# A change to a kernel

A Trainium2 kernel in raw Bass. Each change is traced through the code before it is run; then its result is given, and at the end why.

## The inputs

From the reference program:

~~~python
D_MODEL = 1024
BATCH = 1
SEQ = 256
DEPTH = 2
HEAD_DIM = 64
ATTN_Q_HEADS = 8
ATTN_KV_HEADS = 2
ATTN_GROUP = ATTN_Q_HEADS // ATTN_KV_HEADS
ATTN_WIDTH = ATTN_Q_HEADS * HEAD_DIM
ATTN_KV_WIDTH = ATTN_KV_HEADS * HEAD_DIM
WINDOW = 128
ATTN_BLOCK = 128
RWKV_HEADS = 8
RWKV_WIDTH = RWKV_HEADS * HEAD_DIM
DECAY_LORA = 64
ICLR_LORA = 64
GATE_LORA = 128
RWKV_SIZES = (RWKV_WIDTH, RWKV_WIDTH, RWKV_WIDTH, DECAY_LORA, ICLR_LORA, GATE_LORA)
RWKV_COLS = sum(RWKV_SIZES)
RWKV_LN_EPS = 64e-5
RET_HEADS = 8
RET_WIDTH = RET_HEADS * HEAD_DIM
RET_CHUNK = 128
ROPE_BASE = 10000.0
N_BRANCH = 3
IN_SIZES = (ATTN_WIDTH, ATTN_KV_WIDTH, ATTN_KV_WIDTH, RWKV_COLS,
            RET_WIDTH, RET_WIDTH, RET_WIDTH, RET_WIDTH, N_BRANCH * D_MODEL)
IN_WIDTH = sum(IN_SIZES)
D_FF = -((-8 * D_MODEL) // (3 * 256)) * 256
NORM_EPS = 1e-6
DEPTH_2 = 1
MIX_WIDTH = D_MODEL
MLSTM_WIDTH = MIX_WIDTH // 2
MLSTM_HEADS = 4
MLSTM_HEAD_DIM = MLSTM_WIDTH // MLSTM_HEADS
MLSTM_CHUNK = 128
def setup_inputs(seed=0):
    out = dict(first_inputs(seed))
    for name, value in second_inputs(seed + 1).items():
        if name != "x":
            out[name + "_2"] = value
    return out
def setup_inputs(seed=0):
    import zlib
    import numpy as np
    out = dict(_drawn_inputs(seed))
    spreads = {}
    factors = {'attn_q_norm_g': 8.0,
     'attn_k_norm_g': 8.0,
     'attn_sinks': 29.424,
     'rwkv_w2': 8.0,
     'rwkv_k_k': 7.343,
     'rwkv_k_a': 4.51,
     'rwkv_lnx_g': 4.644,
     'rwkv_lnx_b': 4.991,
     'b_ada_2': 2.696,
     'g_mix_2': 5.49,
     'conv_qk_b_2': 34.292,
     'mlstm_norm_g_2': 8.0,
     'conv_hy_b_2': 3.012,
     'hy_freq_2': 5.851,
     'hyena_norm_g_2': 8.0,
     'g_ffn_2': 5.645,
     'g_final_2': 8.007}
    for name, (base, spread) in spreads.items():
        noise = np.random.default_rng([zlib.crc32(name.encode()), seed]).standard_normal(out[name].shape)
        drawn = base * np.exp(spread * noise) if base else spread * noise
        out[name] = jnp.asarray(drawn.astype(out[name].dtype))
    for name, factor in factors.items():
        out[name] = (out[name] * factor).astype(out[name].dtype)
    return out
~~~

## The kernel

This version passes the check below. Parts that the changes do not touch are left out, as marked.

~~~python
import math
from contextlib import ExitStack
import numpy as np
import concourse.bass as bass
import concourse.mybir as mybir
from concourse.alu_op_type import AluOpType as ALU
F32 = mybir.dt.float32
U32 = mybir.dt.uint32
F32R = mybir.dt.float32r
ACT = mybir.ActivationFunctionType
AX = mybir.AxisListType.X
P = 128
T = 256
TT = T // P
D = 1024
KD = D // P
LAYERS = 2
HD = 64
HEADS = 8
# ... lines 20 to 23 left out
EPS = 1e-6
# ... lines 25 to 29 left out
B_AK, B_AV, B_R, B_K, B_V, B_LORA, B_GD, B_AQ, B_RQ, B_RK, B_RV, B_RG, B_GATE = (
# ... lines 31 to 33 left out
EXPERTS, CAP, F_E = 16, 32, 2048
# ... lines 35 to 39 left out
LAYER_SLOTS, TWO_SLOTS, EXPERT_SLOTS = 45, 12, 12
# ... lines 41 to 66 left out
BASE_LEVEL, LEVELS = 5, 7
BLOCK = 1 << BASE_LEVEL
GROUPS = 2 * TT
SPLIT_A = 8
TILED = list(range(SPLIT_A, N_PROJ // 2))
SPLIT = list(range(SPLIT_A)) + TILED + list(range(S_OUT, LAYER_SLOTS))
PARTS = len(SPLIT) + len(TILED)
FIRST_PARTS = 3
def part_count(l, n, half=1):
    before = sum(2 if m in TILED else 1 for m in SPLIT if m < n)
    return FIRST_PARTS - 1 + PARTS * l + before + (half + 1 if n in TILED else 1)
def low_count(l, n, half=1):
    return part_count(l, n, half) + (half if (l, n) == (0, 1) else l > 0 or n > 1)
C_ID, C_ONES, C_BD, C_PERM, C_DUP, C_COS, C_SIN = 0, 128, 256, 384, 512, 768, 1024
# ... lines 81 to 86 left out
C_N = C_HALF + 2
# ... lines 88 to 92 left out
P2_GMIX, P2_GFFN, P2_GFIN, P2_BIN, P2_BG, P2_CQW, P2_CQB, P2_CHW, P2_CHB, P2_MN, P2_HBIAS, P2_HN, P2_HY = (
# ... lines 94 to 100 left out
def layer_constants():
# ... lines 102 to 106 left out
    half = HD // 2
# ... lines 108 to 117 left out
        at = C_LVL + (n - BASE_LEVEL) * P
# ... lines 119 to 163 left out
    return np.concatenate(parts, axis=1)
def pack_lora(a, l):
    return np.concatenate([np.concatenate([a["rwkv_w2"][l], a["rwkv_a2"][l]], axis=0), a["rwkv_g2"][l]], axis=1)
def pack_second(a):
    rows = lambda v: np.concatenate([v, np.zeros((P - v.shape[0],) + v.shape[1:], v.dtype)], axis=0)
    b = a["b_in_2"][0]
    bias = np.concatenate([b[:2048], b[2064:]])
# ... lines 171 to 175 left out
    return np.concatenate(parts, axis=1)
def build(nc, io):
    ctx = ExitStack()
    with ctx:
# ... lines 180 to 189 left out
        xT = sb("xT", [P, KD, T])
        hT = sb("hT", [P, KD, T])
        con = sb("con", [P, C_N])
        proj = sb("proj", [P, 60, T])
# ... lines 194 to 200 left out
        stat = sb("stat", [P, 68])
        KK_STAT, ATT_STAT, LN_STAT, OC_STAT = stat[:, 0:16], stat[:, 16:36], stat[:, 36:52], stat[:, 52:68]
        cond = sb("cond", [P, KD, 64])
        mod = sb("mod", [P, 48])
        bias = sb("bias", [P, 4])
        PS = ctx.enter_context(nc.psum_tensor("PS", [P, 8, 512], F32))
# ... lines 207 to 218 left out
        def banks(at, n, *dims):
            v = PS[:, at:at + n, :].rearrange("p a b -> p (a b)")
            if dims:
                m = 1
                for d in dims:
                    m *= d
                v = v[:, 0:m]
            if len(dims) == 2:
                v = v.rearrange("p (a b) -> p a b", b=dims[1])
            if len(dims) == 3:
                v = v.rearrange("p (a b c) -> p a b c", b=dims[1], c=dims[2])
            return v
        ident, ones, bd = con[:, C_ID:C_ID + P], con[:, C_ONES:C_ONES + P], con[:, C_BD:C_BD + P]
# ... lines 232 to 241 left out
        GT, Y = w_(7168, HB, T), w_(8192, HB, T)
# ... lines 243 to 329 left out
        wrt = cond.rearrange("p k n -> p (k n)")[:, 264:264 + KD * EXPERTS].rearrange("p (k e) -> p k e", e=EXPERTS)
        p2 = w_(16384, P2_N)
# ... lines 332 to 336 left out
        HYW3, DELTA = w_(8192, 2048), w_(10240, 2048)
        YF = w_(10240, TT, 2, 512)
        TMP = w_(8192, 4, 512)
        WIN = proj[:, 56:60, :].rearrange("p a b -> p (a b)").rearrange("p (a b) -> p a b", b=512)
# ... lines 341 to 347 stand in the diff
        VT2 = proj[:, 48:52, :].rearrange("p a b -> p (a b)").rearrange("p (a b) -> p a b", b=512)
        G4 = proj[:, 52:56, :]
        AA, NM, EMR, ZER = (proj[:, b:b + 2, :] for b in (0, 2, 4, 6))
        ACOL = small[:, 0:16].rearrange("p (d t h) -> p d t h", t=TT, h=H2)
# ... lines 352 to 354 left out
        TOK = proj[:, 0:8, :].rearrange("p a b -> p (a b)").rearrange("p (t d) -> p t d", d=D)
        PICK = cond.rearrange("p k n -> p (k n)")[:, 264:264 + TT * PAIR * CAP].rearrange("p (t s) -> p t s", s=PAIR * CAP)
        GE = proj[:, 24, :]
        ROW = flat(25)
        XS = flat(27).rearrange("p (k s) -> p k s", s=PAIR * CAP)
        HSE, HTE = flat(29), flat(31)
        HE, YE, YE2 = HSE, HSE, HTE
        ZERO = proj[:, 31, 0:P]
        TOKENS = proj[:, 33:41, :]
        AFF = proj[0:EXPERTS, 41, :]
        DIAG = flat(42)
        LOG = proj[:, 44, 0:32].rearrange("p (t e) -> p t e", e=EXPERTS)
        VAL, IDXU, IDXF = proj[0:EXPERTS, 45, 0:32], proj[0:EXPERTS, 45, 32:64], proj[0:EXPERTS, 45, 64:96]
# ... lines 368 to 374 stand in the diff
        SQ1 = proj[:, 50:58, :]
        N_STAT, LOG_SHIFT, TOKEN_SHIFT = stat[:, 8:10], stat[:, 16:16 + EXPERTS], stat[:, 32:40]
        extra_a = proj[:, 8:24, :].rearrange("p a b -> p (a b)")
        extra_b = nc.alloc_sbuf_tensor_at("extra_b", [P, SLOT], F32, offset=place["proj"] + 4 * 49 * T)
        extra_c = proj[:, 33:49, :].rearrange("p a b -> p (a b)")
        extra_halves = (con[:, 256:256 + SLOT // 2], hT[:, :, :].rearrange("p k t -> p (k t)"))
# ... lines 381 to 388 left out
            return place_sems[PLACES[turn(m) % RING_E]]
        def expert_full(pair, m):
            return PLACE_BASE[PLACES[turn(m) % RING_E]] + 16 * (PAIR * EXPERT_SLOTS // RING_E * pair + turn(m) // RING_E + 1)
# ... lines 392 to 412 stand in the diff
        PLACE_BASE = [FULL2 + 32 * 5, FULL2 + 32 * 3, FULL2 + 32 * 4] + [0] * (RING_E - RING)
        def out_place(n):
# ... lines 415 to 420 stand in the diff
            for n in range(TWO_SLOTS):
                if n < RING:
                    sp.wait_ge(block_done, BASE2 - (RING - 1 - n))
                elif n < 8:
                    sp.wait_ge(block_done, BASE2 + 2 * (n - RING + 1))
                else:
                    sp.wait_ge(block_done, BASE2 + 12 + 2 * ((n - 8) // 2))
# ... lines 428 to 431 left out
                else:
                    s, half = out_place(n - 8), n % 2
                    by_rows(io["w_out_2"][0][:, 256 * (n - 8):256 * (n - 7)], s, 256, ring[:, s, 2048 * half:2048 * (half + 1)])
            def expert_load(e, n, m):
# ... lines 436 to 442 left out
                sp.dma_start(expert_slot(m), w.rearrange("(p r) n -> p (r n)", r=rows)).then_inc(place_full(m), 16)
# ... lines 444 to 460 left out
            sp.wait_ge(yt_ready, 4)
            for n in (2, 3, 4):
                first_load(n)
            sp.wait_ge(r_ss, 2)
            first_load(5)
            sp.wait_ge(block_done, BASE2 + 18)
            first_load(6)
            sp.wait_ge(block_done, BASE2 + 20)
            first_load(7)
            w = first_down(2).rearrange("(p h r) n -> h p (r n)", h=2, r=2)
            for half, dst in enumerate(extra_halves):
                sp.dma_start(dst, w[half]).then_inc(con_loaded, 16)
            sp.wait_ge(ix_ready, 1)
            sp.dma_start(extra_c, first_down(3).rearrange(whole, r=4)).then_inc(extra_c_full, 16)
            for m in range(EXPERT_SLOTS, PAIR * EXPERT_SLOTS):
                earlier = m - RING_E - EXTRAS if m < RING_E + EXPERT_SLOTS else m - RING_E
                sp.wait_ge(expert_slots, EXPERT_SLOTS + earlier + 1)
                sp.sem_inc(slot_freed, 1)
                expert_load(m // EXPERT_SLOTS, m % EXPERT_SLOTS, m)
            with sp.Fori(1, EXPERTS // PAIR - 1) as pair:
                for m in range(PAIR * EXPERT_SLOTS):
                    sp.wait_ge(expert_slots, PAIR * EXPERT_SLOTS * pair + EXPERT_SLOTS + m - RING_E + 1)
                    sp.sem_inc(slot_freed, 1)
                    expert_load(PAIR * pair + m // EXPERT_SLOTS, m % EXPERT_SLOTS, m)
            for m in range(PAIR * EXPERT_SLOTS):
                sp.wait_ge(expert_slots, EXPERT_SLOTS * (EXPERTS - PAIR) + EXPERT_SLOTS + m - RING_E + 1)
                sp.sem_inc(slot_freed, 1)
                e, n = EXPERTS - PAIR + m // EXPERT_SLOTS, m % EXPERT_SLOTS
                if e == EXPERTS - 1 and n >= 10:
# ... lines 490 to 501 stand in the diff
            nt = nc.tensor
            def token_sums(bank, x, lo=0, hi=2, last=2):
                for t in range(TT):
                    for k in range(lo, hi):
                        mm = nt.matmul(PS[:, bank + t, 0:1], x[:, k, P * t:P * (t + 1)], ones[:, 0:1], start=(k == 0), stop=(k == last - 1))
                return mm
            def token_rows(bank):
                for t in range(TT):
                    mm = nt.transpose(PS[:, bank, T + P * t:T + P * (t + 1)], N_STAT[:, t:t + 1].broadcast_to([P, P]), ident)
                mm.then_inc(ss2, 1)
# ... lines 512 to 524 left out
            def product(q, weight, moving, kn, n_blocks=2, m=P, scaled=None):
                if q >= 2:
                    if q - 2 < 16:
                        pe.wait_ge(act2, q - 1)
                    else:
                        pe.wait_ge(dve2, q - 17)
# ... lines 531 to 536 left out
            def project(lo, hi, scaled=None):
                for q in range(lo, hi):
                    n, half = q // 2, q % 2
# ... lines 540 to 623 left out
            def hyena():
                for o in range(2):
# ... lines 626 to 660 left out
                    for half in range(2):
                        back(half, 2, 4)
                        back(half + 2, 2, 4).then_inc(yt_ready, 1)
# ... lines 664 to 673 left out
            def out():
# ... lines 675 to 677 left out
                pe.wait_ge(act2, 16)
# ... lines 679 to 683 left out
                    out_part(16, 0, k, k + 1)
                out_part(16, 1, 0, KD).then_inc(block_done, 1)
                out_part(17, 0, 4, KD)
                out_part(17, 1, 0, KD).then_inc(block_done, 1)
# ... lines 688 to 699 stand in the diff
                    for t in range(TT):
                        mm = nt.matmul(PS[:, 2 + t, 0:EXPERTS], TOKENS[:, k, P * t:P * (t + 1)], wrt[:, k, :], start=(k == 0), stop=(k == KD - 1))
                mm.then_inc(rt_logit, 1)
                pe.wait_ge(sq2, 3)
                token_sums(6, SQ_ROUTE).then_inc(ss2, 1)
                def turned_tokens(lo, hi):
                    for i in range(lo, hi):
                        t, g = i // 2, i % 2
                        for b in range(4):
                            mm = nt.transpose(PS[:, 4 + i, P * b:P * (b + 1)], TOKENS[:, 4 * g + b, P * t:P * (t + 1)], ident)
                        mm.then_inc(tok2, 1)
                turned_tokens(0, 2)
                pe.wait_ge(rt_prob, 1)
                for t in range(TT):
                    mm = nt.transpose(PS[0:EXPERTS, 3, P * t:P * (t + 1)], LOG[:, t, :], ident)
# ... lines 715 to 726 stand in the diff
                mm.then_inc(ix_ready, 1)
            def gather(first):
                for k in range(KD):
                    for t in range(TT):
                        if first and k == 0:
                            pe.wait_ge(pick_ready, t + 1)
                        mm = nt.matmul(PS[:, 2, PAIR * CAP * k:PAIR * CAP * (k + 1)], TOK[:, t, 2 * P * (k // 2) + k % 2:2 * P * (k // 2 + 1):2],
                                       PICK[:, t, :], start=(t == 0), stop=(t == TT - 1))
                mm.then_inc(xs_psum, 1)
            def hidden(x, pair, m, n=None):
# ... lines 737 to 743 left out
                mm.then_inc(expert_slots, 1)
# ... lines 745 to 750 left out
            def down_products(d, w):
# ... lines 752 to 755 left out
                mm.then_inc(expert_slots, 1)
# ... lines 757 to 759 left out
            def down_extras():
                pe.wait_ge(extra_a_full, 16)
                down_products(0, lambda c: extra_a[:, c:c + 512])
                pe.wait_ge(extra_b_full, 16)
# ... lines 764 to 766 left out
                pe.wait_ge(extra_c_full, 16)
                down_products(3, lambda c: extra_c[:, c:c + 512])
            def down_half(pair, m, dh):
                w = expert_slot(m)
                pe.wait_ge(place_full(m), expert_full(pair, m) + 16)
                for d in range(2, 4):
                    for c in range(4):
                        at = 512 * (4 * (d - 2) + c)
# ... lines 775 to 785 stand in the diff
            def rest(e, pair, par):
# ... lines 787 to 793 stand in the diff
                for n in range(8):
                    hidden(staged(par), pair, EXPERT_SLOTS * par + n)
                turned(e)
                if par:
                    pe.wait_ge(pick_ready, pair + 4)
                    gather(False)
                rest(e, pair, par)
            def first_expert():
                gather(True)
                pe.wait_ge(ix_out, 1)
                pe.wait_ge(xs_out, 1)
                for n in range(8):
                    if n == 4:
                        pe.wait_ge(pick_ready, 3)
                    hidden(staged(0), 0, first_slot(n), n)
# ... lines 809 to 815 stand in the diff
                    hidden(staged(1), pair, EXPERT_SLOTS + n)
                turned(e)
                for n in (8, 9):
# ... lines 819 to 838 stand in the diff
                with pe.Fori(1, EXPERTS // PAIR - 1) as pair:
                    for par in range(PAIR):
                        expert(PAIR * pair + par, pair, par)
                expert(EXPERTS - 2, EXPERTS // PAIR - 1, 0)
                last_expert()
            pe.wait_ge(sq2, 1)
            token_sums(2, SQ1[:, 0:8:7, :]).then_inc(ss2, 1)
            pe.wait_ge(sq2, 2)
            token_rows(2)
# ... lines 848 to 850 left out
            out()
            pe.sem_inc(expert_slots, EXPERT_SLOTS)
            route()
            experts()
# ... lines 855 to 862 stand in the diff
                    act.wait_ge(h2_scaled, k + 1)
                    na.activation(hT[:, k, :], hT[:, k, :], ACT.Identity, bias=mod[:, k:k + 1]).then_inc(h2_ready, 1)
            def four_roots(n):
                act.wait_ge(r_ss, n)
                na.activation(G_STAT, PS[:, 2, 0:4 * TT], ACT.Sqrt, bias=epsc, scale=1.0 / P).then_inc(r_std, 1)
            def filter_loads():
                act.dma_start(HYW3[0:64, :], io["hy_w3_2"][0]).then_inc(two_loaded, 16)
                act.dma_start(DELTA, io["hy_deltas_2"].partition_broadcast(P).rearrange("p o n -> p (o n)")).then_inc(two_loaded, 16)
            def proj_out(lo, hi):
                for q in range(lo, hi):
                    act.wait_ge(block_done, BASE2 + q + 1)
                    at = IN2_BLOCKS[q // 2]
                    for b in range(2):
                        if at is None:
                            n = 2 * (q % 2) + b
                            ins = na.activation(G4[0:H2, n, :], PS[0:H2, q % 2, T * b:T * (b + 1)], ACT.Identity,
                                                bias=p2[0:H2, P2_BG + n:P2_BG + n + 1])
                        else:
                            n = at + 2 * (q % 2) + b
                            ins = na.activation(proj[:, n, :], PS[:, q % 2, T * b:T * (b + 1)], ACT.Sigmoid if at == 12 else ACT.Identity,
                                                bias=p2[:, P2_BIN + n:P2_BIN + n + 1])
                    ins.then_inc(act2, 1)
            def filter_windows(lo, hi):
                for i in range(lo, hi):
# ... lines 887 to 889 left out
                    na.activation(WIN[:, i % 2, :], DELTA[:, 512 * c:512 * (c + 1)], ACT.Exp, scale=c3[:, D_NT - D_WORK + t:D_NT - D_WORK + t + 1]).then_inc(f_win, 1)
# ... lines 891 to 924 left out
            na.activation(small[:, 0:16], PS[:, 5, 0:16], ACT.Copy).then_inc(m_out, 1)
            for h in range(H2):
                act.wait_ge(m_em, h + 1)
                na.activation(EMS.rearrange("p a b -> p (a b)"), PS[:, 4, :], ACT.Copy).then_inc(m_emo, 1)
# ... lines 929 to 931 left out
            for o in range(2):
                for t in range(TT):
                    act.wait_ge(z_tr, 2 * o + t + 1)
                    na.activation(ZTOK[:, t, :], PS[:, 6 + t if o else (7, 0)[t], :], ACT.Copy).then_inc(z_out, 1)
                if o == 0:
                    act.wait_ge(m_h, H2)
                    na.activation(E2F, HS2, ACT.Square).then_inc(r_sq, 1)
# ... lines 939 to 941 left out
            na.activation(TOKEN_SHIFT.rearrange("p (n a) -> p a n", a=2),
                          PS[:, 5, EXPERTS:EXPERTS + KD].rearrange("p (a n) -> p a n", a=2), ACT.Copy)
            for k in range(KD):
                act.wait_ge(dve2, k // 2 + 1)
                na.activation(TOKENS[:, k, :], xT[:, k, :], ACT.Identity, scale=gs2[:, k:k + 1]).then_inc(h2_ready, 1)
            root(2)
            na.activation(bias[:, 3:4], onec, ACT.Exp)
            act.wait_ge(rt_max, 1)
            na.activation(LOG, LOG, ACT.Exp).then_inc(rt_exp, 1)
            for i in range(4):
# ... lines 952 to 957 stand in the diff
                act.wait_ge(expert_slots, EXPERT_SLOTS * e + EXPERT_SLOTS + 4)
                na.activation(HSE, PS[:, 2, :], ACT.Silu).then_inc(hs_ready, 1)
# ... lines 960 to 973 stand in the diff
            def link(ins):
                count[0] += 1
                ins.then_inc(vec2, 1)
                dve.wait_ge(vec2, count[0])
            def add_squares(sq, n):
                x, part = slice(2 * n, 2 * n + 2), slice(2, 4) if n else slice(0, 2)
                link(nv.tensor_tensor(sq[:, part, :], xT[:, x, :], xT[:, x, :], ALU.mult))
                if n:
# ... lines 982 to 984 left out
                    else:
                        ins.then_inc(sq2, 1)
            def token_roots(n):
                dve.wait_ge(std2, n)
                return nv.reciprocal(N_STAT, N_STAT)
# ... lines 990 to 1085 left out
            def group_norm(n, x, gain, at, gate):
                dve.wait_ge(r_wide, n)
                wide = banks((4, 6)[n - 1], 2, 4, T)
# ... lines 1089 to 1128 left out
            def residual(n, signal, gate, bank):
                for b in range(2):
                    k = 2 * n + b
                    ins = nv.scalar_tensor_tensor(xT[:, k, :], PS[:, bank, T * b:T * (b + 1)], mod[:, gate + k:gate + k + 1], xT[:, k, :],
                                                  ALU.mult, ALU.add)
                ins.then_inc(signal, 1)
            def route():
                m, s = ST4[:, 0:TT], ST4[:, TT:2 * TT]
                wide = lambda a: a.unsqueeze(2).broadcast_to([P, TT, EXPERTS])
# ... lines 1138 to 1145 left out
                dve.wait_ge(rt_exp, 1)
                link(nv.tensor_reduce(s, LOG, AX, ALU.add))
                link(nv.reciprocal(s, s))
                nv.tensor_tensor(LOG, LOG, wide(s), ALU.mult).then_inc(rt_prob, 1)
                dve.wait_ge(rt_tr, 1)
                link(nv.tensor_copy(AFF, PS[0:EXPERTS, 3, 0:T]))
                groups = CAP // 8
                for g in range(groups):
# ... lines 1154 to 1159 left out
                    if g == groups - 2:
                        ins.then_inc(topk_done, 1)
                        dve.wait_ge(topk_done, 1)
# ... lines 1163 to 1165 left out
                eye = ident[0:EXPERTS, 0:EXPERTS].unsqueeze(2).broadcast_to([EXPERTS, EXPERTS, CAP])
                nv.tensor_tensor(DIAG[0:EXPERTS, :].rearrange("p (e s) -> p e s", s=CAP), eye,
                                 IDXF.unsqueeze(1).broadcast_to([EXPERTS, EXPERTS, CAP]), ALU.mult).then_inc(diag_ready, 1)
                for a, src in enumerate((IDXF, VAL)):
                    ins = nv.tensor_copy(REP[:, a, :, :], src.unsqueeze(1).broadcast_to([EXPERTS, 4, CAP]))
                ins.then_inc(topk_done, 1)
                dve.wait_ge(row_ready, 1)
                for t in range(TT):
                    picked(t, PS[:, 3, 0:PAIR * CAP]).then_inc(pick_ready, 1)
# ... lines 1175 to 1188 stand in the diff
                    ins.then_inc(pick_ready, 1)
                def stage(pair):
                    dve.wait_ge(xs_psum, pair + 1)
                    nv.tensor_tensor(XS, banks(2, 1, KD, PAIR * CAP), TOKEN_SHIFT.unsqueeze(2).broadcast_to([P, KD, PAIR * CAP]), ALU.add)\
                        .then_inc(xs_out, 1)
                def gates(e):
                    dve.wait_ge(scattered, e + 1)
                    at = bass.ts(e, 1)
                    nv.tensor_scalar(GE, iota, IG[:, 0, at], IG[:, 1, at], ALU.is_equal, ALU.mult).then_inc(ge_ready, 1)
# ... lines 1198 to 1207 stand in the diff
                pick(1)
                gates(0)
                outputs(0)
                gates(1)
                stage(1)
                outputs(1)
                with dve.Fori(1, EXPERTS // PAIR - 1) as pair:
# ... lines 1215 to 1218 left out
                    stage(pair + 1)
                    outputs(PAIR * pair + 1)
                last = EXPERTS - 1
                gates(last - 1)
# ... lines 1223 to 1235 stand in the diff
            link(nv.scalar_tensor_tensor(gs2, mod[:, 32:40], 1.0, p2[:, P2_GFFN:P2_GFFN + KD], ALU.add, ALU.mult))
            token_roots(1).then_inc(sq2, 1)
            dve.wait_ge(ss2, 2)
            for k in range(KD):
                nv.scalar_tensor_tensor(hT[:, k, :], xT[:, k, :], gs1[:, k:k + 1], PS[:, 2, T:2 * T], ALU.mult, ALU.mult).then_inc(h2_scaled, 1)
# ... lines 1241 to 1243 left out
            for n in range(4):
                dve.wait_ge(block_done, BASE2 + 16 + n + 1)
                residual(n, dve2, 16, OUT_BANK[n])
                dve.wait_ge(dve2, n + 1)
# ... lines 1248 to 1259 stand in the diff
            def load(slot, pieces):
                for dst, src in pieces:
                    sp.dma_start(dst, src).then_inc(ring_full[slot], 16)
            def by_rows(w, slot, cols, place=None):
                place = ring[:, slot, :] if place is None else place
# ... lines 1265 to 1269 left out
            for l in range(LAYERS):
                for n in range(LAYER_SLOTS):
                    if n >= RING:
                        sp.wait_ge(block_done, START + LAYER_BLOCKS * l + SLOT_DONE[n - RING])
                    else:
                        sp.wait_ge(block_done, START + LAYER_BLOCKS * l - (RING - 1 - n))
                    sp.sem_inc(slot_freed, 1)
# ... lines 1277 to 1279 left out
                    elif l + n == 0:
                        v = io["w_in"][0][:, IN_ORDER[0]:IN_ORDER[0] + 512].rearrange("(k p) n -> p k n", p=P)
                        r = ring[:, 0, :].rearrange("p (k n) -> p k n", n=512)
                        sp.dma_start(r[:, :, 0:256], v[:, :, 0:256]).then_inc(two_loaded, 16)
                        load(s, [(r[:, k:k + 4, 256:512], v[:, k:k + 4, 256:512]) for k in (0, 4)])
                    elif n < N_PROJ // 2:
                        by_rows(io["w_in"][l][:, IN_ORDER[n]:IN_ORDER[n] + 512], s, 512)
                        if (l, n) == (0, 1):
                            sp.dma_start(con[:, C_BD:], io["constants"][:, C_BD:]).then_inc(con_loaded, 16)
# ... lines 1289 to 1329 left out
        def _(pe):
# ... lines 1331 to 1560 left out
            def rwkv_levels(l):
# ... lines 1562 to 1564 left out
                for lev in range(BASE_LEVEL, LEVELS):
                    last = lev == LEVELS - 1
# ... lines 1567 to 1717 left out
            def mix(l, br, lo, hi):
                src, at, ready = ((proj, B_AQ, oa_out), (Y, 0, ob_ready), (proj, B_RQ, oc_ready))[br]
# ... lines 1720 to 1810 left out
        def _(act):
# ... lines 1812 to 1852 left out
            def lora_outputs():
                for n, (dst, col) in enumerate(((X1, PL_W0), (AT, PL_A0))):
                    act.wait_ge(lora_done, n + 1)
                    for b in range(HB):
                        na.activation(dst[:, b, :], PS[:, 2 + 2 * n + b // 2, T * (b % 2):T * (b % 2 + 1)], ACT.Sigmoid,
                                      bias=par[:, col + b:col + b + 1]).then_inc(lora_out, 1)
# ... lines 1859 to 2027 left out
        def _(dve):
            nv = nc.vector
            count = [0]
            def link(ins):
                count[0] += 1
                ins.then_inc(vec_order, 1)
                dve.wait_ge(vec_order, count[0])
# ... lines 2035 to 2150 left out
            def diagonal_blocks(lo, hi):
                dve.wait_ge(l_taken, GROUPS)
                for n in range(lo, hi):
                    c = slice(BLOCK * n, BLOCK * (n + 1))
                    src = LM[c, :, c].rearrange("p u c -> p c u").unsqueeze(2).broadcast_to([BLOCK, BLOCK, 2, TT * HEADS])
# ... lines 2156 to 2235 left out
            def attention(l):
# ... lines 2237 to 2269 left out
                for rnd, (t, heads) in enumerate(ROUNDS):
                    n, w = len(heads), P * (t + 1)
                    s = SCO.rearrange("p (a b) -> p a b", b=w)
                    wide = lambda a: a[:, 0:n].unsqueeze(2).broadcast_to([P, n, w])
# ... lines 2274 to 2362 left out
            def residual(l, q0, n, blocks, next_slots, m, gain):
                for i in range(n):
                    dve.wait_ge(block_done, done(l, q0 + i))
                    x = xT[:, blocks * i:blocks * (i + 1), :]
                    nv.tensor_tensor(x, x, banks(bank(l, q0 + i), 1, blocks, T), ALU.add).then_inc(dve_taken, 1)
                    dve.wait_ge(dve_taken, taken_at(l, q0 + i))
                    if gain is not None:
                        for k in range(blocks * i, blocks * (i + 1)):
                            unscaled_high(m, k, gain)
                        if blocks == 2 or i % 2:
                            square(blocks * i // 2)
                        for k in range(blocks * i, blocks * (i + 1)):
                            unscaled_low(m, k, gain)
                    elif i in (1, 3, 5):
                        pair = slice(i - 1, i + 1)
                        link(nv.tensor_tensor(SQ1[:, pair, :], xT[:, pair, :], xT[:, pair, :], ALU.mult))
                        if i > 1:
                            link(nv.tensor_tensor(SQ1[:, 0:2, :], SQ1[:, 0:2, :], SQ1[:, pair, :], ALU.add))
                    elif i == 6:
                        link(nv.tensor_tensor(SQ1[:, 6, :], xT[:, 6, :], xT[:, 6, :], ALU.mult))
                        link(nv.tensor_tensor(SQ1[:, 0, :], SQ1[:, 0, :], SQ1[:, 1, :], ALU.add))
                        link(nv.tensor_tensor(SQ1[:, 0, :], SQ1[:, 0, :], SQ1[:, 6, :], ALU.add))
                    if i in next_slots:
                        low_weights(*next_slots[i])
# ... lines 2387 to 2473 left out
def kernel(**inputs):
# ... lines 2475 to 2490 left out
    arrays["constants_2"] = second_constants()
    nc = bacc.Bacc("TRN2", target_bir_lowering=False, num_devices=1, dynamic_dma_scratch_size=1024)
    io = {}
# ... lines 2494 to 2500 stand in the diff
~~~

## The check

Each version is built for the chip and then run in the instruction-level simulator with its race detector on. The run must end, and the outputs must be finite and agree with the reference within bounds. A version can fail by a data race, a semaphore race, a deadlock, NaN or inf, wrong values, a read of memory that it has not written, or a refusal by the build. The simulator fills memory that was never written with NaN and refuses most reads of bytes that still belong to an earlier tile.

## Change 1, to the kernel above

~~~diff
--- before.py
+++ after.py
@@ -341,7 +341,6 @@
         ZTOK = WIN
         YT_BANK = [6, 0, 7, 1]
         OUT_BANK = [3, 1, 0, 1]
-        OUT_ENDS = [3, 5, 7]
         E2, EMS, NUM = w_(0, 2, TT, T), w_(1024, 2, T), w_(1536, 2, T)
         HS2 = w_(2048, H2, T)
         LF, BB = (tri[:, n * 512:(n + 1) * 512].rearrange("p (a b) -> p a b", b=T) for n in range(2))
@@ -368,7 +367,11 @@
         REP = proj[0:EXPERTS, 46, :].rearrange("p (a r s) -> p a r s", r=4, s=CAP)
         IG = small[:, 32:64].rearrange("p (a e) -> p a e", e=EXPERTS)
         ST4 = stat[:, 40:40 + 2 * TT]
-        SQ_ROUTE, SQ2 = proj[:, 24:28, :], proj[:, 0:8, :]
+        SQ_ROUTE = proj[:, 24:28, :]
+        GATE_ROW, GAIN_ROW = (xT[:, 4 * n:4 * n + 4, :].rearrange("p k t -> p (k t)") for n in range(2))
+        OUT = hT[:, :, :].rearrange("p k t -> p (k t)").rearrange("p (t h n) -> p t h n", t=TT, h=2)
+        SQUARES = proj[:, 0:8, :].rearrange("p a b -> p (a b)").rearrange("p (h t n) -> p h t n", h=2, t=TT)
+        PARTS = stat[:, 44:48].rearrange("p (h t) -> p h t", t=TT)
         E2F = w_(0, 4, T)
         G_STAT = stat[:, 0:4 * TT]
         more_slots = w_(0, 4, SLOT)
@@ -392,21 +395,21 @@
         def first_slot(m):
             return m + EXTRAS if m < EXTRA else m
         names2 = """two_loaded f_hid f_arg f_sin f_abs f_win f_h f_filt f_sum kf_ready kf_out
-            sq2 ss2 std2 h2_ready act2 dve2 conv_ready conv_act gate_rows ln_rows rows_ready em_rows
+            sq2 ss2 std2 h2_ready out_ready act2 dve2 conv_ready conv_act gate_rows ln_rows rows_ready em_rows
             m_tr m_out m_s m_em m_emo m_arg m_exp m_w m_num m_h
             z_tr z_out u2_ready yf_ready yt_ready z_ready2 r_sq r_ss r_std r_rs r_wide cat_ready
-            tok2 tok2_out tok2_low rt_logit rt_max rt_exp rt_prob rt_tr topk_done ix_ready ix_out diag_ready row_ready pick_ready xs_psum xs_out
+            tok2 tok2_out far_ready rt_logit rt_max rt_exp rt_prob rt_tr topk_done ix_ready ix_out diag_ready row_ready pick_ready xs_psum xs_out
             expert_slots xs_staged ge_ready hs_ready he_ready ht_ready ht_out ye_ready scattered
-            moe_sum vec2 out_done place6 place7 h2_scaled z_conv ye_last extra_a_full extra_b_full extra_c_full""".split()
+            vec2 out_done place6 place7 h2_scaled z_conv extra_a_full extra_b_full extra_c_full rows_made rows_taken part_sums""".split()
         again = list(L.values())
         S = {n: again[i - 1] if 0 < i <= len(again) else sem(n) for i, n in enumerate(names2)}
         (two_loaded, f_hid, f_arg, f_sin, f_abs, f_win, f_h, f_filt, f_sum, kf_ready, kf_out,
-         sq2, ss2, std2, h2_ready, act2, dve2, conv_ready, conv_act, gate_rows, ln_rows, rows_ready, em_rows,
+         sq2, ss2, std2, h2_ready, out_ready, act2, dve2, conv_ready, conv_act, gate_rows, ln_rows, rows_ready, em_rows,
          m_tr, m_out, m_s, m_em, m_emo, m_arg, m_exp, m_w, m_num, m_h,
          z_tr, z_out, u2_ready, yf_ready, yt_ready, z_ready2, r_sq, r_ss, r_std, r_rs, r_wide, cat_ready,
-         tok2, tok2_out, tok2_low, rt_logit, rt_max, rt_exp, rt_prob, rt_tr, topk_done, ix_ready, ix_out, diag_ready, row_ready, pick_ready, xs_psum, xs_out,
+         tok2, tok2_out, far_ready, rt_logit, rt_max, rt_exp, rt_prob, rt_tr, topk_done, ix_ready, ix_out, diag_ready, row_ready, pick_ready, xs_psum, xs_out,
          expert_slots, xs_staged, ge_ready, hs_ready, he_ready, ht_ready, ht_out, ye_ready, scattered,
-         moe_sum, vec2, out_done, place6, place7, h2_scaled, z_conv, ye_last, extra_a_full, extra_b_full, extra_c_full) = (S[n] for n in names2)
+         vec2, out_done, place6, place7, h2_scaled, z_conv, extra_a_full, extra_b_full, extra_c_full, rows_made, rows_taken, part_sums) = (S[n] for n in names2)
         BASE2 = START + LAYERS * LAYER_BLOCKS
         FULL2 = 32 * LAYERS * LAYER_SLOTS // RING
         place_sems = ring_full + [place6, place7]
@@ -415,6 +418,7 @@
             return (2, 2, 0, 0)[n]
         def out_full(n):
             return FULL2 + 32 * (4, 4, 5, 5)[n]
+        YB = [6, 7, 0, 1]
         IN2_ORDER = [(0, 512), (512, 512), (2048, 16), (1024, 512), (2064, 512), (2576, 512), (3088, 512), (1536, 512)]
         IN2_BLOCKS = [0, 4, None, 8, 16, 20, 24, 12]
         def second_sync(sp, load, by_rows):
@@ -490,12 +494,11 @@
                     expert_half(e, n - 10, m)
                 else:
                     expert_load(e, n, m)
-            y = io["yT"].rearrange("(k p) t -> p k t", p=P)
-            for n, last in enumerate(OUT_ENDS):
-                k = slice(OUT_ENDS[n - 1] + 1 if n else 0, last + 1)
-                sp.wait_ge(h2_ready, 2 * KD + 1 + n)
-                sp.dma_start(y[:, k, :], hT[:, k, :]).then_inc(out_done, 16)
-            sp.wait_ge(out_done, 16 * len(OUT_ENDS))
+            for t in range(TT):
+                sp.wait_ge(out_ready, t + 1)
+                sp.wait_ge(far_ready, t + 1)
+                sp.dma_start(io["y"][P * t:P * (t + 1), :], OUT[:, t, :, :].rearrange("p h n -> p (h n)")).then_inc(out_done, 16)
+            sp.wait_ge(out_done, 16 * TT)
         def second_pool(pool):
             pool.wait_ge(layer_go, LAYERS)
         def second_tensor(pe):
@@ -688,12 +691,17 @@
                 for n in (2, 3):
                     out_loaded(n)
                     product(16 + n, lambda b, k: weight(n, b, k), lambda k: hT[:, k, :], KD)
-            YB = [6, 7, 0, 1]
-            def zero_banks(chosen):
-                for b in chosen:
-                    for t in range(TT):
-                        mm = nt.matmul(PS[:, b, T * t:T * (t + 1)], ZERO, con[:, 0:T], start=True, stop=False, skip_group_check=True)
+            def residual_banks(chosen):
+                for i in chosen:
+                    t, half = i // 2, i % 2
+                    for b in range(4):
+                        mm = nt.matmul(PS[:, YB[i], P * b:P * (b + 1)], xT[:, 4 * half + b, P * t:P * (t + 1)], ident,
+                                       start=(b == 0), stop=False, skip_group_check=True)
                 return mm
+            def broad_rows(column):
+                for k in range(KD):
+                    mm = nt.transpose(PS[:, 4 + k // 4, P * (k % 4):P * (k % 4 + 1)], column(k).broadcast_to([P, P]), ident)
+                mm.then_inc(rows_made, 1)
             def route():
                 for k in range(KD):
                     pe.wait_ge(h2_ready, KD + k + 1)
@@ -715,12 +723,16 @@
                 mm.then_inc(rt_tr, 1)
                 turned_tokens(2, 4)
                 pe.wait_ge(dve2, 4)
-                zero_banks(YB[2:4])
+                residual_banks((2, 3))
                 pe.wait_ge(tok2_out, 4)
-                zero_banks(YB[0:2]).then_inc(scattered, 1)
+                residual_banks((0, 1)).then_inc(scattered, 1)
+                broad_rows(lambda k: mod[:, 40 + k:41 + k])
+                pe.wait_ge(rows_taken, 1)
+                broad_rows(lambda k: p2[:, P2_GFIN + k:P2_GFIN + k + 1])
                 pe.wait_ge(diag_ready, 1)
                 nt.matmul(PS[:, 3, :], ones[0:EXPERTS, :], DIAG[0:EXPERTS, :], start=True, stop=True).then_inc(row_ready, 1)
                 pe.wait_ge(topk_done, 2)
+                pe.wait_ge(rows_taken, 2)
                 for a in range(2):
                     mm = nt.matmul(PS[:, 4, EXPERTS * a:EXPERTS * (a + 1)], REP[:, a, :, :].rearrange("p a b -> p (a b)"),
                                    ident[0:EXPERTS, 0:EXPERTS], start=True, stop=True)
@@ -775,11 +787,13 @@
                         mm = nt.matmul(PS[32 * c:32 * c + 32, 5 - dh, :], HTE[:, P * c + 32 * d:P * c + 32 * (d + 1)],
                                        w[:, at:at + 512], start=False, stop=(d == 3))
                 mm.then_inc(expert_slots, 1)
-            def scatter(lo, hi):
-                for b in range(lo, hi):
-                    src = (YE, YE2)[b // 4]
-                    mm = nt.matmul(PS[:, YB[b // 2], T * (b % 2):T * (b % 2 + 1)], src[:, P * (b % 4):P * (b % 4 + 1)], GE,
-                                   start=False, stop=False, skip_group_check=True)
+            def scatter(half, t):
+                return nt.matmul(PS[:, YB[2 * t + half], :], GE[:, P * t:P * (t + 1)], (YE, YE2)[half],
+                                 start=False, stop=False, skip_group_check=True)
+            def scatter_all():
+                for half in range(2):
+                    for t in range(TT):
+                        mm = scatter(half, t)
                 mm.then_inc(scattered, 1)
             def staged(par):
                 return lambda k: XS[:, k, CAP * par:CAP * (par + 1)]
@@ -787,7 +801,7 @@
                 for n in range(8, EXPERT_SLOTS):
                     down(pair, EXPERT_SLOTS * par + n)
                 pe.wait_ge(ye_ready, 2 * e + 2)
-                scatter(0, KD)
+                scatter_all()
             def expert(e, pair, par):
                 if par == 0:
                     pe.wait_ge(xs_out, pair + 1)
@@ -809,7 +823,7 @@
                 turned(0)
                 down_extras()
                 pe.wait_ge(ye_ready, 2)
-                scatter(0, KD)
+                scatter_all()
             def last_expert():
                 e, pair = EXPERTS - 1, EXPERTS // PAIR - 1
                 for n in range(8):
@@ -819,20 +833,12 @@
                     down(pair, EXPERT_SLOTS + n)
                 down_half(pair, EXPERT_SLOTS + 10, 0)
                 pe.wait_ge(ye_ready, 2 * e + 1)
-                scatter(0, 2)
-                pe.wait_ge(sq2, 4)
-                token_sums(2, SQ2, 0, 2, KD)
+                for t in range(TT):
+                    scatter(0, t).then_inc(scattered, 1)
                 down_half(pair, EXPERT_SLOTS + 11, 1)
-                scatter(2, 4)
-                pe.wait_ge(ye_last, 1)
-                scatter(4, 6)
-                scatter(6, 8)
-                for n in range(1, 4):
-                    pe.wait_ge(sq2, 4 + n)
-                    mm = token_sums(2, SQ2, 2 * n, 2 * n + 2, KD)
-                mm.then_inc(ss2, 1)
-                pe.wait_ge(sq2, 8)
-                token_rows(4)
+                pe.wait_ge(ye_ready, 2 * e + 2)
+                for t in range(TT):
+                    scatter(1, t).then_inc(scattered, 1)
             def experts():
                 first_expert()
                 expert(1, 0, 1)
@@ -855,8 +861,8 @@
         def second_scalar(act):
             na = nc.scalar
             def root(n):
-                act.wait_ge(ss2, (1, 3, 4)[n - 1])
-                at = (2, 6, 2)[n - 1]
+                act.wait_ge(ss2, (1, 3)[n - 1])
+                at = (2, 6)[n - 1]
                 na.activation(N_STAT, PS[:, at:at + TT, 0], ACT.Sqrt, bias=epsc, scale=1.0 / D).then_inc(std2, 1)
             def shifted():
                 for k in range(KD):
@@ -952,6 +958,9 @@
                 t, g = i // 2, i % 2
                 act.wait_ge(tok2, i + 1)
                 na.activation(TOK[:, t, 512 * g:512 * (g + 1)], PS[:, 4 + i, :], ACT.Identity, scale=N_STAT[:, t:t + 1]).then_inc(tok2_out, 1)
+            for row in (GATE_ROW, GAIN_ROW):
+                act.wait_ge(rows_made, 1 if row is GATE_ROW else 2)
+                na.activation(row, banks(4, 2, 1024), ACT.Copy).then_inc(rows_taken, 1)
             act.wait_ge(ix_ready, 1)
             na.activation(IG.rearrange("p a b -> p (a b)"), PS[:, 4, 0:32], ACT.Copy).then_inc(ix_out, 1)
             with act.Fori(0, EXPERTS) as e:
@@ -960,14 +969,17 @@
                 act.wait_ge(ht_ready, e + 1)
                 na.activation(HTE, PS[:, 4, :], ACT.Copy).then_inc(ht_out, 1)
             na.activation(bias[:, 3:4], onec, ACT.Sqrt)
-            for n in range(4):
-                x = slice(2 * n, 2 * n + 2)
-                act.wait_ge(moe_sum, n + 1)
-                na.activation(SQ2[:, x, :], xT[:, x, :], ACT.Square).then_inc(sq2, 1)
-                if n == 0:
-                    act.wait_ge(expert_slots, EXPERT_SLOTS * (EXPERTS + 1))
-                    na.activation(YE2, PS[:, 4, :], ACT.Copy).then_inc(ye_last, 1)
-            root(3)
+            for half in range(2):
+                for t in range(TT):
+                    act.wait_ge(scattered, EXPERTS + 2 * half + t + 1)
+                    na.activation(SQUARES[:, half, t, :], PS[:, YB[2 * t + half], :], ACT.Square, accum_out=PARTS[:, half, t:t + 1]).then_inc(part_sums, 1)
+            for t in range(TT):
+                act.wait_ge(sq2, 4)
+                act.wait_ge(part_sums, 3 + t)
+                na.activation(N_STAT[:, t:t + 1], PARTS[:, 1, t:t + 1], ACT.Sqrt, bias=PARTS[:, 0, t:t + 1], scale=1.0 / D).then_inc(std2, 1)
+            for t in range(TT):
+                act.wait_ge(sq2, 5 + t)
+                na.activation(OUT[:, t, 0, :], OUT[:, t, 0, :], ACT.Identity, scale=N_STAT[:, t:t + 1]).then_inc(out_ready, 1)
         def second_vector(dve):
             nv = nc.vector
             count = [0]
@@ -1175,14 +1187,9 @@
                 nv.tensor_copy(ROW, PS[:, 3, :]).then_inc(pick_ready, 1)
             def picked(t, slots):
                 return nv.tensor_scalar(PICK[:, t, :], slots, c3[:, D_TOK - D_WORK + t:D_TOK - D_WORK + t + 1], None, ALU.is_equal)
-            def gained(lo, hi):
-                for k in range(lo, hi):
-                    if k % 2 == 0:
-                        dve.wait_ge(moe_sum, k // 2 + 1)
-                    ins = nv.tensor_scalar(hT[:, k, :], xT[:, k, :], p2[:, P2_GFIN + k:P2_GFIN + k + 1], None, ALU.mult)
-                link(ins)
             def experts():
                 iota = c3[:, 0:T]
+                dve.wait_ge(rows_taken, 2)
                 def pick(pair):
                     for t in range(TT):
                         ins = picked(t, ROW[:, bass.ts(pair, PAIR * CAP)])
@@ -1198,10 +1205,12 @@
                     dve.wait_ge(expert_slots, EXPERT_SLOTS * e + EXPERT_SLOTS + 8)
                     dve.wait_ge(hs_ready, e + 1)
                     nv.tensor_tensor(HE, HSE, PS[:, 3, :], ALU.mult).then_inc(he_ready, 1)
+                def gated(half):
+                    nv.tensor_tensor((YE, YE2)[half], PS[:, 5 - half, :], GATE_ROW[:, 512 * half:512 * (half + 1)], ALU.mult).then_inc(ye_ready, 1)
                 def outputs(e):
                     dve.wait_ge(expert_slots, EXPERT_SLOTS * e + 2 * EXPERT_SLOTS)
-                    nv.tensor_copy(YE, PS[:, 5, :]).then_inc(ye_ready, 1)
-                    nv.tensor_copy(YE2, PS[:, 4, :]).then_inc(ye_ready, 1)
+                    gated(0)
+                    gated(1)
                 dve.wait_ge(ix_out, 1)
                 stage(0)
                 dve.wait_ge(pick_ready, 3)
@@ -1223,13 +1232,20 @@
                 outputs(last - 1)
                 gates(last)
                 dve.wait_ge(expert_slots, EXPERT_SLOTS * last + 2 * EXPERT_SLOTS - 1)
-                nv.tensor_copy(YE, PS[:, 5, :]).then_inc(ye_ready, 1)
-                for n, b in enumerate((6, 7, 0, 1)):
-                    dve.wait_ge(scattered, EXPERTS + n + 1)
-                    residual(n, moe_sum, 40, b)
-                    if n == 0:
-                        gained(0, 2)
-                gained(2, KD)
+                gated(0)
+                for t in range(TT):
+                    dve.wait_ge(scattered, EXPERTS + t + 1)
+                    dve.wait_ge(part_sums, t + 1)
+                    nv.tensor_tensor(OUT[:, t, 0, :], PS[:, YB[2 * t], :], GAIN_ROW[:, 0:512], ALU.mult)
+                nv.tensor_scalar(PARTS[:, 0, :], PARTS[:, 0, :], 1.0 / D, EPS, ALU.mult, ALU.add).then_inc(sq2, 1)
+                dve.wait_ge(expert_slots, EXPERT_SLOTS * last + 2 * EXPERT_SLOTS)
+                gated(1)
+                for t in range(TT):
+                    dve.wait_ge(std2, 2 + t + 1)
+                    nv.reciprocal(N_STAT[:, t:t + 1], N_STAT[:, t:t + 1]).then_inc(sq2, 1)
+                    dve.wait_ge(sq2, 5 + t)
+                    nv.scalar_tensor_tensor(OUT[:, t, 1, :], PS[:, YB[2 * t + 1], :], N_STAT[:, t:t + 1], GAIN_ROW[:, 512:1024], ALU.mult, ALU.mult)\
+                        .then_inc(far_ready, 1)
             nv.tensor_tensor(SQ1[:, 7, :], xT[:, 7, :], xT[:, 7, :], ALU.mult).then_inc(sq2, 1)
             dve.wait_ge(two_loaded, 2 * 16)
             link(nv.scalar_tensor_tensor(gs1, mod[:, 8:16], 1.0, p2[:, P2_GMIX:P2_GMIX + KD], ALU.add, ALU.mult))
@@ -1248,12 +1264,6 @@
                 add_squares(SQ_ROUTE, n)
             route()
             experts()
-            token_roots(3).then_inc(sq2, 1)
-            dve.wait_ge(ss2, 5)
-            for n, last in enumerate(OUT_ENDS):
-                k = slice(OUT_ENDS[n - 1] + 1 if n else 0, last + 1)
-                wide = PS[:, 4, T:2 * T].unsqueeze(1).broadcast_to([P, k.stop - k.start, T])
-                nv.tensor_tensor(hT[:, k, :], hT[:, k, :], wide, ALU.mult).then_inc(h2_ready, 1)
         block = ctx.enter_context(nc.Block())
         @block.sync
         def _(sp):
@@ -2494,7 +2504,7 @@
     for n, v in arrays.items():
         v = arrays[n] = np.ascontiguousarray(v)
         io[n] = nc.dram_tensor(f"in_{n}", v.shape, mybir.dt.from_np(v.dtype), kind="ExternalInput").ap()
-    io["yT"] = nc.dram_tensor("out_yT", (D, T), F32, kind="ExternalOutput").ap()
+    io["y"] = nc.dram_tensor("out_y", (T, D), F32, kind="ExternalOutput").ap()
     build(nc, io)
     r = run_bass_kernel_spmd(nc, [{f"in_{n}": v for n, v in arrays.items()}], core_ids=[0])
-    return np.ascontiguousarray(r.results[0]["out_yT"].T)[None]
+    return np.ascontiguousarray(r.results[0]["out_y"])[None]
~~~

### Trace

1. Hunks in order.
 - `OUT_ENDS` goes. New views: `GATE_ROW`, `GAIN_ROW` (xT), `OUT` (hT), `SQUARES` (proj 0:8), `PARTS` (stat 44:48).
 - Names: `out_ready`, `far_ready`, `rows_made`, `rows_taken`, `part_sums` added; `tok2_low`, `moe_sum`, `ye_last` removed.
 - `YB` is hoisted.
 - SP stores two token blocks of `y`.
 - PE: `residual_banks` (banks 6, 7, 0, 1), `broad_rows` (banks 4, 5), transposed `scatter`, new `last_expert` end.
 - ACT: row copies, squares with `accum_out`, roots, final scale.
 - DVE: `gated`, new ending; old norm tail removed.
 - Output is `y` (T, D).

2. Views. `GATE_ROW` is xT blocks 0..3 flattened, 4*256 = 1024 columns; `GAIN_ROW` is blocks 4..7. `OUT` covers 8*256 = 2048 = 2*2*512. `SQUARES` has the same size. `PARTS` takes stat 44..47; `ST4` ends at 43, `TOKEN_SHIFT` at 39, `N_STAT` is 8..9. No overlap. Does local `PARTS` break `part_count`? That function is at module level and reads the global; inner uses in left-out lines cannot be judged.

3. Name lists. The string and the tuple match one by one: `h2_ready out_ready act2`, `tok2_out far_ready rt_logit`, `scattered vec2 out_done`, and the tail `rows_made rows_taken part_sums`. Five in, three out, so two more semaphores at most. Aliases onto layer semaphores shift; the clearing lines are left out.

4. `residual_banks`. For i=2: t=1, half=0, bank `YB[2]`=0; lhsT `xT[:, b, 128:256]`, moving `ident`, so out[token, d] = x. Does a second group wipe the first? Only b=0 has start. It clears the bank's bits; b=1..3 find their columns clear and overwrite, setting bits, as the Trainium skill's PSUM page describes for groups with disjoint columns. All 512 columns and 128 partitions end set, so `scatter` with `start=False` adds everywhere. Banks 0 and 1 follow `pe.wait_ge(dve2, 4)`, which covers the last DVE residual (reads and xT writes). Banks 6 and 7 follow `tok2_out` 4.

5. `broad_rows`. Transposing a broadcast column gives out[i, j] = column[j]; k=0..3 fill bank 4, 4..7 bank 5, column 128k+p being feature 128k+p. Banks 4 and 5 held turned tokens, released by `tok2_out` 4. The second call waits `rows_taken` 1; the index matmuls into bank 4 wait `rows_taken` 2. ACT copies with `banks(4, 2, 1024)` after `rows_made` 1 and 2. `mod` has 48 columns, so 40..47 fit; `P2_GFIN` was read at the end by the removed `gained`, and `more_slots` ends at 16384 where p2 starts.

6. May ACT overwrite xT then? Its readers are `residual_banks` (PE, issued before the increment; matmuls complete in program order), ACT's own `TOKENS` products, and DVE's residual and `add_squares`. The DVE reads precede the sq2 increment to 3, which PE takes at `pe.wait_ge(sq2, 3)` before any `rows_made`. No later xT reader is printed. The old end readers, `residual(n, moe_sum...)`, the Square and `gained`, are all removed. Closed.

7. Cycle in routing? ACT reaches the copies after its four `tok2` waits; all four turned tokens precede `broad_rows` on PE. DVE waits `rows_taken` only in `experts`, after `route`, so `diag_ready` and `topk_done` still arrive. No cycle.

8. Scatter counts. `residual_banks` gives scattered 1, expert e's `scatter_all` gives e+2, so after expert 14 it is 16. `gates(15)` waits 16. In `last_expert` the increments are 17 (bank 6), 18 (bank 0), 19 (bank 7), 20 (bank 1). ACT waits 16+2*half+t+1: 17, 18, 19, 20 for banks 6, 0, 7, 1. They agree.
 lhsT `GE[:, P*t:...]` is [128, 128] and moving YE [128, 512]: one bank. The sum runs over the same 128 partitions as before, with YE columns as features. The gate now multiplies YE per column, which commutes with the sum.

9. `gated`: one PSUM and one SBUF input, legal on DVE. YE is HSE, YE2 is HTE. `outputs(e)` waits for 12e+24, when all down products have read HTE. For e=15, `gated(0)` waits 203, reads bank 5 and writes HSE; PE's `down_half(..., 1)`, which writes bank 4 and reads HTE, comes after PE's wait for ye_ready 31, which `gated(0)` raises. `gated(1)` waits 204. ye_ready becomes 31 = 2e+1, then 32 = 2e+2, matching PE.
 GE is ready as `gates` precedes `gated` on DVE.

10. The end, by bank. Bank 6: ACT squares after 17, part_sums 1; DVE then reads it after `part_sums` t+1. Bank 0 likewise at 18 and 2. Could ACT and DVE meet in a bank? DVE takes each near bank only after its square; far banks 7 and 1 only after `std2` 3 and 4, which follow part_sums 3 and 4. PE is done with each bank by the matching `scattered`. No collision.

11. Statistics. Part sums come as h0t0=1, h0t1=2, h1t0=3, h1t1=4. DVE scales `PARTS[:, 0, :]` after 2: sum/D + EPS, sq2 4. Is 4 right? Printed increments are SQ1, `token_roots(1)`, route squares: 3, agreeing with the waits of 3 and the old wait of 4. ACT waits sq2 4 and part_sums 3+t; root of far/D + near, std2 3 and 4 after two earlier roots. Reciprocals give sq2 5 and 6. DVE waits on its own 5+t before using `N_STAT` as scalar, so the stale-scalar hazard on the Trainium skill's VectorE page is closed.
 `accum_out` overwriting rather than adding: ScalarE's tables page says the accumulator output sums along the free dimension; its carry across instructions is not stated, and nothing printed contradicts a fresh sum per instruction.

12. ACT's `OUT[:, t, 0, :]` scale reads DVE's product. Those products carry no increment, but the later DVE instruction that raises sq2 to 4 follows on DVE's FIFO, and ACT waits 5+t besides. DVE writes the far half, distinct bytes. `SQUARES` covers TOK, whose last gather precedes expert 15's scatter. hT's expert weights were read by `down_extras` in expert 0.

13. Store. SP waits `out_ready` t+1 (ACT) and `far_ready` t+1 (DVE), each raised by one engine in t order. Row t*128+p gets 1024 contiguous columns in feature order; the host no longer transposes. `out_done` 32 ends it.
 Last cycle check: DVE's wait for 17 needs ye_ready 31, already given; PE's wait for 32 needs `gated(1)`, which needs expert slots 204, raised by PE beforehand. It drains.

14. No fault follows from the printed lines. The riskiest new access is ACT writing the gate row over xT; `pe.wait_ge(sq2, 3)` followed by `mm.then_inc(rows_made, 1)` closes it. What remains are the shifted semaphore aliases and the `PARTS` name in left-out lines. The forecast is a pass.

Verdict before the run: it passes the check (chance of passing: 80 in 100).

### Result

The version passed the check. It also gave the right result on a Trainium2 chip.

## Why change 1 passed

A near version failed with a semaphore race:

~~~text
SemaphoreRace: DVE (I-13883) increments semaphore 143:bonus_out from 2 to 3 and is not ordered after SP (I-770)'s wait for it >= 2, which can be met by Activation (I-11628) (incremented it to 2) and also by this update: on hardware the wait may pass after either.
~~~

From that version to this one (the hunks that bear on the fault; one other is left out):

~~~diff
--- before.py
+++ after.py
@@ -399,5 +399,5 @@
             m_tr m_out m_s m_em m_emo m_arg m_exp m_w m_num m_h
             z_tr z_out u2_ready yf_ready yt_ready z_ready2 r_sq r_ss r_std r_rs r_wide cat_ready
-            tok2 tok2_out tok2_low rt_logit rt_max rt_exp rt_prob rt_tr topk_done ix_ready ix_out diag_ready row_ready pick_ready xs_psum xs_out
+            tok2 tok2_out far_ready rt_logit rt_max rt_exp rt_prob rt_tr topk_done ix_ready ix_out diag_ready row_ready pick_ready xs_psum xs_out
             expert_slots xs_staged ge_ready hs_ready he_ready ht_ready ht_out ye_ready scattered
             vec2 out_done place6 place7 h2_scaled z_conv extra_a_full extra_b_full extra_c_full rows_made rows_taken part_sums""".split()
@@ -408,5 +408,5 @@
          m_tr, m_out, m_s, m_em, m_emo, m_arg, m_exp, m_w, m_num, m_h,
          z_tr, z_out, u2_ready, yf_ready, yt_ready, z_ready2, r_sq, r_ss, r_std, r_rs, r_wide, cat_ready,
-         tok2, tok2_out, tok2_low, rt_logit, rt_max, rt_exp, rt_prob, rt_tr, topk_done, ix_ready, ix_out, diag_ready, row_ready, pick_ready, xs_psum, xs_out,
+         tok2, tok2_out, far_ready, rt_logit, rt_max, rt_exp, rt_prob, rt_tr, topk_done, ix_ready, ix_out, diag_ready, row_ready, pick_ready, xs_psum, xs_out,
          expert_slots, xs_staged, ge_ready, hs_ready, he_ready, ht_ready, ht_out, ye_ready, scattered,
          vec2, out_done, place6, place7, h2_scaled, z_conv, extra_a_full, extra_b_full, extra_c_full, rows_made, rows_taken, part_sums) = (S[n] for n in names2)
@@ -496,5 +496,6 @@
                     expert_load(e, n, m)
             for t in range(TT):
-                sp.wait_ge(out_ready, 2 * (t + 1))
+                sp.wait_ge(out_ready, t + 1)
+                sp.wait_ge(far_ready, t + 1)
                 sp.dma_start(io["y"][P * t:P * (t + 1), :], OUT[:, t, :, :].rearrange("p h n -> p (h n)")).then_inc(out_done, 16)
             sp.wait_ge(out_done, 16 * TT)
@@ -1245,5 +1246,5 @@
                     dve.wait_ge(sq2, 5 + t)
                     nv.scalar_tensor_tensor(OUT[:, t, 1, :], PS[:, YB[2 * t + 1], :], N_STAT[:, t:t + 1], GAIN_ROW[:, 512:1024], ALU.mult, ALU.mult)\
-                        .then_inc(out_ready, 1)
+                        .then_inc(far_ready, 1)
             nv.tensor_tensor(SQ1[:, 7, :], xT[:, 7, :], xT[:, 7, :], ALU.mult).then_inc(sq2, 1)
             dve.wait_ge(two_loaded, 2 * 16)
~~~

The easiest place to break is the end, where each token block of `OUT` is finished by two engines. ACT scales `OUT[:, t, 0, :]` and DVE writes `OUT[:, t, 1, :]`; one store by SP then reads both halves.

The near version gave both engines one semaphore, with `sp.wait_ge(out_ready, 2 * (t + 1))`. The message calls the semaphore `bonus_out`; the line `again[i - 1]` reuses earlier semaphores, so this is likely `out_ready` under its first name. SP's wait for 2 was met by an Activation increment to 2, while DVE's increment from 2 to 3 was not ordered after that wait. The pair is likely ACT's scale for t = 0 and DVE's write for t = 1. DVE waits for `sq2` at `5 + t`, which its own reciprocal raises, and never for ACT's scale. Two DVE increments could therefore make 2 and let block 0 be stored with its near half unscaled.

The passing version waits `out_ready` for `t + 1` and `far_ready` for `t + 1`. Only ACT raises the first and only DVE the second in the printed ending, each in t order, so every value has one meaning. The rule for a `>=` wait on increments of 1 is that an increment which the wait does not count must be ordered after that wait or after the increments that it counts. The simulator and the chip both passed this version; no chip run of the near version is shown.

The trace in hindsight. The forecast was right. Step 13 decided it: `out_ready` and `far_ready` are each "raised by one engine in t order", and that is the difference from the near version. Step 14 named ACT's write over xT as the riskiest access instead; it is closed too, but the near run's message concerns the store. The recount holds: `scattered` 17 to 20, `ye_ready` 31 and 32, slots 203 and 204, `sq2` 4, 5 and 6, `std2` 3 and 4, `out_done` 32. Left-out lines carried step 3's semaphore clearing and part of step 12's `down_extras`. The pass settles these for this version, in the simulator and in the chip run.

To carry over. When a change makes one store wait for two engines that each finish part of every block, check whether one shared count could be reached by one engine running ahead into its next block; separate semaphores per engine give each wait one meaning.
